# A change to a kernel

A Trainium2 kernel in Tile. Each change is traced through the code before it is run; then its result is given, and at the end why.

## The inputs

From the reference program:

~~~python
D_MODEL = 2048
BATCH = 1
SEQ = 256
DEPTH = 1
DEC_BATCH = 8
DEC_SEQ = 1
PAST_LEN = 1024
PAGE_SIZE = 128
MEM_LEN = 256
CHUNK = 128
G_GROUPS = 8
G_WIDTH = 768
G_GDIM = G_WIDTH // G_GROUPS
SWA_HEADS = 12
SWA_KV = 4
SWA_HD = 64
SWA_WIDTH = SWA_HEADS * SWA_HD
SWA_KV_WIDTH = SWA_KV * SWA_HD
WINDOW = 128
QBLOCK = 128
MEM_HEADS = 4
MEM_HD = 128
MEM_WIDTH = MEM_HEADS * MEM_HD
N_BRANCH = 3
D_FF = 5632
CONV_W = 3
EPS = 1e-6
N_IN = 2 * G_WIDTH + SWA_WIDTH + 2 * SWA_KV_WIDTH + MEM_WIDTH + N_BRANCH * D_MODEL
kernel_name = 'hybrid_gmlp_swa_mem_convffn_step'
_drawn_inputs = setup_inputs
def setup_inputs(seed: int = 0) -> dict:
    key = jax.random.key(seed)
    ks = jax.random.split(key, 32)
    def nrm(k, shape, scale):
        return jax.random.normal(k, shape, jnp.float32) * scale
    win_buf = min(WINDOW, PAST_LEN)
    return {
        'x_prompt': nrm(ks[0], (BATCH, SEQ, D_MODEL), 1.0),
        'x_sample': nrm(ks[1], (DEC_BATCH, DEC_SEQ, D_MODEL), 1.0),
        'cache_swa_k': nrm(ks[2], (DEPTH, DEC_BATCH, win_buf, SWA_KV, SWA_HD), 1.0),
        'cache_swa_v': nrm(ks[3], (DEPTH, DEC_BATCH, win_buf, SWA_KV, SWA_HD), 1.0),
        'cache_mem_k': nrm(ks[4], (DEPTH, DEC_BATCH, MEM_LEN, MEM_HEADS, MEM_HD), 1.0),
        'cache_mem_v': nrm(ks[5], (DEPTH, DEC_BATCH, MEM_LEN, MEM_HEADS, MEM_HD), 1.0),
        'state_conv': nrm(ks[6], (DEPTH, DEC_BATCH, CONV_W - 1, 2 * D_FF), 1.0),
        'mem_prompt': nrm(ks[7], (BATCH, MEM_LEN, D_MODEL), 1.0),
        'norm_mix_g': 1.0 + nrm(ks[8], (DEPTH, D_MODEL), 0.02),
        'w_in': nrm(ks[9], (DEPTH, D_MODEL, N_IN), D_MODEL ** -0.5),
        'gmlp_norm_g': 1.0 + nrm(ks[10], (DEPTH, G_WIDTH), 0.02),
        'gmlp_ws': nrm(ks[11], (DEPTH, G_GROUPS, CHUNK, CHUNK), 0.5 * CHUNK ** -0.5),
        'gmlp_bs': 1.0 + nrm(ks[12], (DEPTH, G_GROUPS, CHUNK), 0.02),
        'attn_sinks': nrm(ks[13], (DEPTH, SWA_HEADS), 0.5),
        'mem_norm_g': 1.0 + nrm(ks[14], (DEPTH, D_MODEL), 0.02),
        'w_mem_kv': nrm(ks[15], (DEPTH, D_MODEL, 2 * MEM_WIDTH), D_MODEL ** -0.5),
        'w_br_g': nrm(ks[16], (DEPTH, G_WIDTH, D_MODEL), G_WIDTH ** -0.5),
        'w_br_a': nrm(ks[17], (DEPTH, SWA_WIDTH, D_MODEL), SWA_WIDTH ** -0.5),
        'w_br_m': nrm(ks[18], (DEPTH, MEM_WIDTH, D_MODEL), MEM_WIDTH ** -0.5),
        'w_out': nrm(ks[19], (DEPTH, D_MODEL, D_MODEL), D_MODEL ** -0.5),
        'norm_ffn_g': 1.0 + nrm(ks[20], (DEPTH, D_MODEL), 0.02),
        'w_up': nrm(ks[21], (DEPTH, D_MODEL, 2 * D_FF), D_MODEL ** -0.5),
        'conv_w': nrm(ks[22], (DEPTH, CONV_W, 2 * D_FF), CONV_W ** -0.5),
        'conv_b': nrm(ks[23], (DEPTH, 2 * D_FF), 0.02),
        'w_down': nrm(ks[24], (DEPTH, D_FF, D_MODEL), D_FF ** -0.5),
        'final_norm_g': 1.0 + nrm(ks[25], (D_MODEL,), 0.02),
    }
def setup_inputs(seed=0):
    import zlib
    import numpy as np
    out = dict(_drawn_inputs(seed))
    spreads = {}
    factors = {'norm_mix_g': 2.766,
     'gmlp_norm_g': 21.27,
     'gmlp_bs': 21.907,
     'attn_sinks': 49.456,
     'mem_norm_g': 21.352,
     'norm_ffn_g': 8.039,
     'conv_b': 10.993,
     'final_norm_g': 20.107,
     'cache_mem_k': 5.028,
     'cache_mem_v': 4.705}
    for name, (base, spread) in spreads.items():
        noise = np.random.default_rng([zlib.crc32(name.encode()), seed]).standard_normal(out[name].shape)
        drawn = base * np.exp(spread * noise) if base else spread * noise
        out[name] = jnp.asarray(drawn.astype(out[name].dtype))
    for name, factor in factors.items():
        out[name] = (out[name] * factor).astype(out[name].dtype)
    return out
~~~

## The kernel

This version passes the check below. Parts that the changes do not touch are left out, as marked.

~~~python
import math
from contextlib import ExitStack
import concourse.bass as bass
import concourse.tile as tile
from concourse import mybir
from concourse.masks import make_identity
from concourse._compat import with_exitstack
F32 = mybir.dt.float32
F32R = mybir.dt.float32r
BF16 = mybir.dt.bfloat16
AF = mybir.ActivationFunctionType
ALU = mybir.AluOpType
AX = mybir.AxisListType
PSUM = bass.MemoryType.PSUM
D = 2048
NP = 256
NS = 8
NT = NP + NS
KB = D // 128
FF = 5632
FB = FF // 128
EPS = 1e-6
QS = 64 ** -0.5
# ... lines 24 to 30 left out
class InOrder:
    def __init__(self, tc, eng):
        self.tc, self.eng, self.prev = tc, eng, None
    def __getattr__(self, name):
        f = getattr(self.eng, name)
        def call(*a, **k):
            r = f(*a, **k)
            if self.prev is not None:
                self.tc.add_manual_dep(r.ins, self.prev.ins.name,
                                       mybir.DependencyInfo(mybir.DependencyClass.NoSync,
                                                            mybir.DependencyReason.DATA), reason="order")
            self.prev = r
            return r
        return call
@with_exitstack
def body(ctx, tc, x_prompt, x_sample, cache_swa_k, cache_swa_v, cache_mem_k, cache_mem_v, state_conv,
         mem_prompt, norm_mix_g, w_in, gmlp_norm_g, gmlp_ws, gmlp_bs, attn_sinks, mem_norm_g, w_mem_kv,
         w_br_g, w_br_a, w_br_m, w_out, norm_ffn_g, w_up, conv_w, conv_b, w_down, final_norm_g,
         slope_col,
         y_prompt, y_sample, o_kp, o_vp, o_ks, o_vs, o_mk, o_mv, o_gp, o_gs, o_cp, o_cs):
    nc = tc.nc
    V, S, T, Y, G = (InOrder(tc, e) for e in (nc.vector, nc.scalar, nc.tensor, nc.sync, nc.gpsimd))
    add_, mul_, sub_ = ALU.add, ALU.mult, ALU.subtract
    cst = ctx.enter_context(tc.tile_pool(name="cst", bufs=1))
    res = ctx.enter_context(tc.tile_pool(name="res", bufs=1))
# ... lines 56 to 66 stand in the diff
        assert slot > clock[0], (slot, clock[0])
        TL.setdefault(slot, []).append(fn)
    def later(n, fn):
        at(clock[0] + n, fn)
    def pump():
        clock[0] += 1
        for fn in TL.pop(clock[0], ()):
            fn()
# ... lines 75 to 128 stand in the diff
    gT = cst.tile([128, 64], F32, name="gT")
    cvT = cst.tile([128, 4, 88], F32, name="cvT")
    r_bc = cst.tile([128, NT], F32, name="r_bc")
# ... lines 132 to 195 stand in the diff
        V.tensor_copy(gT[:, 16:64], tp[:, 0:48])
# ... lines 197 to 203 stand in the diff
        los = [wp.tile([128, 512], F32R, name="wlo", tag="wlo", bufs=6) for _ in range(2)]
        vs = []
        for j in range(2):
            v = (raw[:, j, :n], his[j][:, :n], los[j][:, :n])
            if pairs:
                v = (v[0].rearrange("p (h i d) -> p h i d", h=2, i=3),) + tuple(
                    x.rearrange("p (i h d) -> p h i d", h=2, i=3) for x in v[1:])
            vs.append(v)
        for r, h, l in vs:
# ... lines 213 to 218 stand in the diff
        ws, nxt, pos = {}, 0, 0
        for i, (sp, fn) in enumerate(items):
# ... lines 221 to 252 stand in the diff
                    for j in range(2):
                        kb = 2 * kc + j
                        hi, lo = blk(ws[j][0], m), blk(ws[j][1], m)
                        T.matmul(o, lhsT=hi, rhs=ahi[:, kb, :], start=kb == 0, stop=False)
                        T.matmul(o, lhsT=hi, rhs=alo[:, kb, :], start=False, stop=False)
# ... lines 258 to 265 stand in the diff
            items.append(((lambda raw, kc=kc: load(raw, kc), 128 * nm, pairs), chunk(kc)))
    def wload(w, c0, n, r0=0):
        def load(raw, kc):
            a = r0 + 256 * kc
            Y.dma_start(raw[:, :, :n], w[a:a + 256, c0:c0 + n].rearrange("(j p) n -> p j n", p=128))
        return load
    def r_evac(name, b0, f=None):
        def evac(m, ps):
            if f is None:
                V.tensor_tensor(R[name][:, b0 + m, :], ps, r_bc, op=mul_)
            else:
                V.scalar_tensor_tensor(out=R[name][:, b0 + m, :], in0=ps, scalar=f, in1=r_bc, op0=mul_, op1=mul_)
        return evac
    win = w_in[0]
    def xab():
        return xhi, xlo
    def f6(name, dt=F32):
        R[name] = R["mix"].tile([128, 6, NT], dt, name=name, tag="f6", bufs=5)
        return R[name]
# ... lines 285 to 319 stand in the diff
        if i < 4:
            ml = M["ml", i] = R["me"].tile([128, 2, 512], F32, name="ml", tag="ml", bufs=2)
            Y.dma_start(ml, mem_prompt[0, :, 512 * i:512 * i + 512].rearrange("(t p) f -> p t f", p=128))
    def mem_prep(kc):
        me = R["me"]
        ml = M["ml", kc // 2][:, :, 256 * (kc % 2):256 * (kc % 2) + 256]
        tp = mis_t("mtp")
        for j in range(2):
            for tb in range(2):
                c = 256 * j + 128 * tb
                T.transpose(out=tp[:, c:c + 128], in_=ml[:, tb, 128 * j:128 * j + 128], identity=ident)
        mhi = me.tile([128, 2, 256], F32R, name="mhi", bufs=2)
        mlo = me.tile([128, 2, 256], F32R, name="mlo", bufs=2)
        g = [gT[:, 16 + 2 * kc + j:17 + 2 * kc + j] for j in range(2)]
        for j in range(2):
            S.activation(mhi[:, j, :], tp[:, 256 * j:256 * j + 256], AF.Copy, scale=g[j])
        for j in range(2):
            V.scalar_tensor_tensor(out=mlo[:, j, :], in0=tp[:, 256 * j:256 * j + 256], scalar=g[j], in1=mhi[:, j, :],
                                   op0=mul_, op1=sub_)
        junk = me.tile([128, 256], BF16, name="junk", bufs=1)
        for tb in range(2):
            S.activation(junk, ml[:, tb, :], AF.Square, accum_out=ssm[:, tb, kc:kc + 1])
        M[kc] = (mhi, mlo)
        if kc % 2:
            later(13, lambda: mem_load(kc // 2 + 2))
    def pre_m(kc):
        if kc == 0:
            f4("qmT")
            R["me"] = st_me.enter_context(tc.tile_pool(name="me", bufs=1, side="right"))
# ... lines 349 to 352 left out
    gemm(wload(win, 2816, 512), KB, 4, xab, r_evac("qmT", 0, MS), pre=pre_m)
    def mem_norm():
        vm = sm.tile([128, 2], F32, name="vm", bufs=1)
        def a():
            V.reduce_sum(vm, ssm, axis=AX.X)
            V.tensor_scalar(vm, vm, 1.0 / D, EPS, op0=mul_, op1=add_)
            M["n"] = inv_sqrt(rmm, vm, [128, 2])
            M["n"][0]()
        later(3, a)
        later(6, lambda: M["n"][1]())
    def mem_out(c):
        for tb in range(2):
            tr = slice(128 * tb, 128 * tb + 128)
            a = M["acc"][2 * c + tb]
            if c == 0:
                t = M["mk", tb] = R["me"].tile([128, 512], F32, name="mk", tag="ml", bufs=2)
            else:
                t = R["mv_tm"][:, tb, :]
            if tb == 0:
                V.tensor_scalar(t, a, rmm[:, tb:tb + 1], None, op0=mul_)
            else:
                S.activation(t, a, AF.Copy, scale=rmm[:, tb:tb + 1])
            M["o", c, tb] = ((o_mk, o_mv)[c][0, 0, tr].rearrange("t h d -> t (h d)"), t)
        def st():
            for tb in range(2):
                G.dma_start(*M["o", c, tb])
        later(3, st)
    def mk_trans(tb):
        tp = mis_t("mktp")
        mk = M["mk", tb]
        for h in range(4):
            T.transpose(out=tp[:, 128 * h:128 * h + 128], in_=mk[:, 128 * h:128 * h + 128], identity=ident)
        later(2, lambda: S.copy(R["mkT"][:, :, 128 * tb:128 * tb + 128], tp.rearrange("p (h t) -> p h t", h=4)))
    def mem_chunk(kc, c):
        def mm(ws):
            if kc == 0 and c == 0:
                M["acc"] = [acc_t("macc") for _ in range(4)]
            if c == 0 and kc < 7:
                mem_prep(kc + 1)
                if kc == 6:
                    mem_norm()
            mhi, mlo = M[kc]
            for j in range(2):
                hi, lo = ws[j]
                first, last = kc == 0 and j == 0, kc == 7 and j == 1
                for tb in range(2):
                    a = slice(128 * tb, 128 * tb + 128)
                    o = M["acc"][2 * c + tb]
                    T.matmul(o, lhsT=mhi[:, j, a], rhs=hi, start=first, stop=False)
                    T.matmul(o, lhsT=mhi[:, j, a], rhs=lo, start=False, stop=False)
                    T.matmul(o, lhsT=mlo[:, j, a], rhs=hi, start=False, stop=last)
                    if last and tb == 1:
                        mem_out(c)
                    pump()
        return mm
    for kc in range(8):
        for c in range(2):
            items.append(((lambda raw, kc=kc, c=c: wload(w_mem_kv[0], 512 * c, 512)(raw, kc), 512, False),
                          mem_chunk(kc, c)))
    def after_mem():
        f6("uT")
        f6("vT")
    act(after_mem)
    for c in range(2):
        gemm(wload(win, 384 * c, 384), KB, 3, xab, r_evac("uT", 3 * c))
    for c in range(2):
        gemm(wload(win, 768 + 384 * c, 384), KB, 3, xab, r_evac("vT", 3 * c))
    def plan():
        b0 = clock[0]
        def p(slot, fn, *a):
            at(b0 + slot, (lambda: fn(*a)) if a else fn)
        f6("oa_hi", F32R)
        f6("oa_lo", F32R)
# ... lines 426 to 432 left out
    def mem_closed():
        st_me.close()
        f4("om_hi", F32R)
        f4("om_lo", F32R)
    def conv_plan(p, b):
        sv = state_conv[0].rearrange("b r (n q i) -> q (b r) n i", q=4, i=32)
        st = {}
        def opening():
            s5 = st["p"] = st_s5.enter_context(tc.tile_pool(name="s5", bufs=1))
            st["crow"] = []
            for c in range(4):
                crow = s5.tile([88, 128], F32, name="crow", bufs=4)
                Y.dma_start(crow, (conv_w[0, c] if c < 3 else conv_b[0]).rearrange("(k p) -> k p", p=128))
                st["crow"].append(crow)
            for c in range(2):
                load(c)
        def load(c):
# ... lines 450 to 457 left out
        def rows(c, k):
# ... lines 459 to 480 left out
    def swa_plan(p, b):
        st, A, B = {}, {}, {}
# ... lines 483 to 503 left out
        def kv_tokens():
            kvT = R["kvT"]
# ... lines 506 to 532 left out
        def scores(t):
            q, half, i = heads[t]
            qT, kvT = R["qT"], R["kvT"]
# ... lines 536 to 539 left out
        def biased(t):
# ... lines 541 to 545 left out
            nm = A["nm", t] = sm.tile([128, 2], F32, name="nm")
# ... lines 547 to 549 left out
        def expd(t):
            q, half, i = heads[t]
            h = 6 * q + 3 * half + i
            s, nm = A["s", t], A.pop(("nm", t))
# ... lines 554 to 615 left out
        def load(n, src, b):
# ... lines 617 to 626 left out
            V.tensor_copy(KT[:, :, 128:129], R["kvT"][:, 0:2, 256 + b:257 + b])
# ... lines 628 to 633 left out
        def s_bias(k):
            sS = B["sS", k] = st["s"].tile([128, 129], F32, name="sS", tag="sS", bufs=2)
            V.scalar_tensor_tensor(out=sS, in0=st["Ds"], scalar=st["slc"], in1=B["ps"][:, 0:129], op0=mul_, op1=add_)
            nm = B["nm", k] = sm.tile([128, 1], F32, name="nm1")
            V.reduce_max(nm, sS, axis=AX.X)
            V.tensor_scalar(nm, nm, st["sinkc"], -1.0, op0=ALU.max, op1=mul_)
        def s_exp(k):
            sS, nm = B["sS", k], B["nm", k]
# ... lines 642 to 712 left out
    def mem_plan(p):
        A, st = {}, {}
# ... lines 715 to 721 left out
        def q_store():
            qs = st["k"].tile([8, 512], F32, name="qs")
# ... lines 724 to 744 left out
        def s_max():
            nm = A["nm"] = sm.tile([32, 1], F32, name="nm3", bufs=1)
# ... lines 747 to 755 left out
        def s_back():
            tp = A["st2"] = mis_t("stt2")
            for jb in range(2):
                T.transpose(out=tp[:, 32 * jb:32 * jb + 32], in_=A["pS"][:, 128 * jb:128 * jb + 128],
                            identity=ident[:32, :32])
# ... lines 761 to 809 left out
        def maxed(h):
            nm = A["nm", h] = sm.tile([128, 2], F32, name="nm2", bufs=2)
            V.reduce_max(nm, A["ps", h].rearrange("p (a b) -> p a b", a=2), axis=AX.X)
            V.tensor_scalar(nm, nm, -1.0, None, op0=mul_)
        def expd(h):
            p_ = A["p", h] = st["v"].tile([128, 2, 256], F32, name="p_", tag="p_", bufs=2)
            den = A["d", h] = sm.tile([128, 2], F32, name="den2", bufs=2)
            ps, nm = A.pop(("ps", h)), A["nm", h]
# ... lines 818 to 871 left out
    def gmlp_plan(p, b):
        st, A = {}, {}
# ... lines 874 to 907 left out
        def rows(tb):
            return (128, st["vg"][:, tb, :]) if tb < 2 else (8, st["vs"])
        def v_trans(tb, i):
            n, _ = rows(tb)
            tp = A["v", tb, i] = mis_t("vgtp")
            for k in range(4 - 2 * i):
                T.transpose(out=tp[:n, 128 * k:128 * k + 128], in_=R["vT"][:, 4 * i + k, 128 * tb:128 * tb + n],
                            identity=ident)
# ... lines 916 to 933 left out
        def mix(gp):
# ... lines 935 to 946 left out
        def m_trans(bp):
            tp = A["t", bp] = mis_t("mtp_")
            for k in range(2):
                for tb in range(2):
                    f = 128 * (2 * bp + k)
                    T.transpose(out=tp[:, 256 * k + 128 * tb:256 * k + 128 * tb + 128], in_=st["vg"][:, tb, f:f + 128],
                                identity=ident)
# ... lines 954 to 956 left out
        def s_mix():
            v = st["vs"].rearrange("p (g c) -> p g c", g=8)
            V.tensor_tensor(v, v, st["w00"].unsqueeze(2).to_broadcast([8, 8, 96]), op=mul_)
            V.tensor_tensor(v, v, st["b00"].unsqueeze(2).to_broadcast([8, 8, 96]), op=add_)
        def s_trans():
            tp = A["s"] = mis_t("astp")
            for k in range(6):
                T.transpose(out=tp[:, 8 * k:8 * k + 8], in_=st["vs"][:, 128 * k:128 * k + 128], identity=ident[:8, :8])
        def s_mul():
            V.tensor_tensor(R["uT"][:, :, 256:264], A.pop("s")[:, 0:48].rearrange("p (b t) -> p b t", b=6),
                            R["uT"][:, :, 256:264], op=mul_)
            f6("og_hi", F32R)
            f6("og_lo", F32R)
        def o_hi(i):
            k = slice(2 * i, 2 * i + 2)
            S.copy(R["og_hi"][:, k, :], R["uT"][:, k, :])
        def o_lo(i):
            k = slice(2 * i, 2 * i + 2)
            V.tensor_tensor(R["og_lo"][:, k, :], R["uT"][:, k, :], R["og_hi"][:, k, :], op=sub_)
# ... lines 976 to 985 left out
        for tb in range(3):
# ... lines 987 to 992 left out
        for tb in range(3):
            p(b + 29 + 2 * tb, v_norm, tb)
        p(b + 34, v_store)
        for gp in range(4):
            p(b + 36 + 2 * gp, mix, gp)
# ... lines 998 to 1007 left out
        p(b + 61, st_s1.close)
    def gates(gi):
        for br in range(3):
            def pre(kc, br=br):
                if kc == 0:
                    R["gt", gi, br] = R["gtp%d" % (gi % 2)].tile([128, 4, NT], F32, name="gt", tag="gt")
            def evac(m, ps, br=br):
                gt = R["gt", gi, br]
                V.tensor_tensor(gt[:, m, :], ps, r_bc, op=mul_)
                if m % 2:
                    later(2, lambda: S.activation(gt[:, m - 1:m + 1, :], gt[:, m - 1:m + 1, :], AF.Sigmoid))
            gemm(wload(win, 3328 + D * br + 512 * gi, 512), KB, 4, xab, evac, pre=pre)
    def wload_a(c0):
        def load(raw, kc):
            for j in range(2):
                q, i = (2 * kc + j) // 3, (2 * kc + j) % 3
                for half in range(2):
                    a = 64 * (6 * q + 3 * half + i)
                    Y.dma_start(raw[64 * half:64 * half + 64, j, :], w_br_a[0, a:a + 64, c0:c0 + 512])
        return load
    def open_gt():
        R["gtp1"] = st_gt.enter_context(tc.tile_pool(name="gtp1", bufs=3, side="right"))
    def open_merge():
        drain()
        st_pb.close()
        mg = st_mg.enter_context(tc.tile_pool(name="mg", bufs=1))
        R["m"] = (mg.tile([128, KB, NT], F32R, name="mghi"), mg.tile([128, KB, NT], F32R, name="mglo"))
# ... lines 1035 to 1038 left out
    def branch(gi):
        c0 = 512 * gi
        for br, (ld_, nk, nm) in enumerate(((wload(w_br_g[0], c0, 512), 6, "og"), (wload_a(c0), 6, "oa"),
                                            (wload(w_br_m[0], c0, 512), 4, "om"))):
            def evac(m, ps, br=br):
                g0, gt = R["gt", gi, 0], R["gt", gi, br]
                V.tensor_tensor(gt[:, m, :], ps, gt[:, m, :], op=mul_)
                if br:
                    later(2, lambda: V.tensor_tensor(g0[:, m, :], g0[:, m, :], gt[:, m, :], op=add_))
                if br == 2:
                    hi, lo = (x[:, 4 * gi + m, :] for x in R["m"])
                    later(3, lambda: S.copy(hi, g0[:, m, :]))
                    later(5, lambda: V.tensor_tensor(lo, g0[:, m, :], hi, op=sub_))
            gemm(ld_, nk, 4, lambda nm=nm: (R[nm + "_hi"], R[nm + "_lo"]), evac)
# ... lines 1053 to 1058 left out
    def square(kb):
        if kb == 0:
            S.activation(ssum, xT[:, kb, :], AF.Square)
            return ssum
        sq = sm.tile([128, NT], F32, name="sq", tag="sq", bufs=4)
        S.activation(sq, xT[:, kb, :], AF.Square)
        return sq
    def open_xg():
        R["xg"] = (res.tile([128, KB, NT], F32R, name="xg_hi", tag="xhi"),
                   res.tile([128, KB, NT], F32R, name="xg_lo", tag="xlo"))
    act(open_xg)
    def out_evac(gi):
        def evac(m, ps):
            kb = 4 * gi + m
            x = xT[:, kb, :]
            hi, lo = (t[:, kb, :] for t in R["xg"])
            g = gT[:, 32 + kb:33 + kb]
            V.tensor_tensor(x, ps, x, op=add_)
            def one():
                S.activation(hi, x, AF.Copy, scale=g)
                sq = square(kb)
                if kb:
                    later(2, lambda: G.tensor_tensor(ssum, ssum, sq, op=add_))
                later(2, lambda: V.scalar_tensor_tensor(out=lo, in0=x, scalar=g, in1=hi, op0=mul_, op1=sub_))
            later(1, one)
        return evac
# ... lines 1085 to 1094 stand in the diff
        st_mix.close()
        ff = R["ff"] = ctx.enter_context(tc.tile_pool(name="ff", bufs=1))
        R["a"] = (ff.tile([128, 24, NT], F32R, name="ahi"), ff.tile([128, 24, NT], F32R, name="alo"))
        R["C"] = [ff.tile([128, 4, 32], F32, name="C%d" % i) for i in range(2)]
        R["CT"] = ff.tile([128, 88, 32], F32, name="CT")
        for c in R["C"]:
            G.memset(c, 0.0)
    act(open_ff)
    def taps(n0, ab, st, a0):
        H, t = st["H", ab], st[ab]
        def bias(m):
            n = n0 + m
            S.activation(t[:, m, :], H[:, m, 2:], AF.Identity, scale=cvT[:, 2, n:n + 1], bias=cvT[:, 3, n:n + 1])
        def tap(m, i):
            n = n0 + m
            V.scalar_tensor_tensor(out=t[:, m, 0:256], in0=H[:, m, i:256 + i], scalar=cvT[:, i, n:n + 1],
                                   in1=t[:, m, 0:256], op0=mul_, op1=add_)
        def rows():
            V.tensor_tensor(t[:, :, 256:264], t[:, :, 256:264], P8[:, n0:n0 + 4, :], op=add_)
            G.tensor_copy(R["C"][ab][:, :, 0:10], H[:, :, 256:266])
        def turn():
            V.transpose(R["CT"][:, n0:n0 + 4, :].rearrange("p n i -> p (n i)"),
                        R["C"][ab].rearrange("p n i -> p (n i)"))
        for m in range(4):
            later(1 + 4 * m, lambda m=m: bias(m))
            later(3 + 4 * m, lambda m=m: tap(m, 1))
            later(5 + 4 * m, lambda m=m: tap(m, 0))
        later(18, rows)
        later(21, turn)
        if ab == 0:
# ... lines 1125 to 1127 left out
        for c in range(2):
            o, a = slice(2 * c, 2 * c + 2), slice(a0 + 2 * c, a0 + 2 * c + 2)
            later(20 + 2 * c, lambda o=o: V.tensor_tensor(t[:, o, :], st[0][:, o, :], t[:, o, :], op=mul_))
            later(22 + 2 * c, lambda o=o, a=a: S.copy(ahi[:, a, :], t[:, o, :]))
            later(24 + 2 * c, lambda o=o, a=a: V.tensor_tensor(alo[:, a, :], t[:, o, :], ahi[:, a, :], op=sub_))
    def conv_group(gq, half):
        f0 = 4 * gq if half == 0 else 24 + 4 * gq
        st = {}
        for ab in range(2):
            n0 = f0 + FB * ab
            def pre(kc, ab=ab):
                if kc == 0:
                    st["H", ab] = R["ff"].tile([128, 4, NT + 2], F32, name="H", bufs=2)
                    G.memset(st["H", ab][:, :, 0:2], 0.0)
                    st[ab] = R["ff"].tile([128, 4, NT], F32, name="t", bufs=3)
            def evac(m, ps, n0=n0, ab=ab):
                V.tensor_tensor(st["H", ab][:, m, 2:], ps, r2_bc, op=mul_)
                if m == 3:
                    taps(n0, ab, st, 4 * gq)
            gemm(wload(w_up[0], 128 * n0, 512), KB, 4, lambda: R["xg"], evac, pre=pre)
    def conv_out(half):
        cp = o_cp[0, 0].rearrange("r (n q i) -> q r n i", q=4, i=32)
        cs = o_cs[0, :, 1, :].rearrange("b (n q i) -> q b n i", q=4, i=32)
        f0, n = ((0, 24), (24, 20))[half]
        def part(q, ab):
            ns = slice(f0 + FB * ab, f0 + FB * ab + n)
            G.dma_start(cp[q][:, ns, :], R["CT"][32 * q:32 * q + 2, ns, :])
            G.dma_start(cs[q][:, ns, :], R["CT"][32 * q + 2:32 * q + 10, ns, :])
        for q in range(4):
            for ab in range(2):
                later(4 + 10 * (2 * q + ab), lambda q=q, ab=ab: part(q, ab))
    last_sq = []
    def down(gi, half, nk):
        def pre(kc):
            if kc == 0 and half == 1 and gi == 0:
                R["y"] = res.tile([128, 2, D], F32, name="y_tm", tag="xhi")
            if kc == (nk - 4) // 2 and gi == 0:
# ... lines 1165 to 1171 stand in the diff
            kb = 4 * gi + m
            x = xT[:, kb, :]
            V.tensor_tensor(x, ps, x, op=add_)
            if half == 0:
                return
            yg, g = R["yg"], gT[:, 48 + kb:49 + kb]
            def one():
                sq = square(kb)
                if gi == 3 and m > 1:
                    last_sq.append(sq)
                elif kb:
                    later(2, lambda: G.tensor_tensor(ssum, ssum, sq, op=add_))
                V.tensor_scalar(yg[:, m, :], x[:, 0:NP], g, None, op0=mul_)
                if gi == 3 and m == 0:
                    R["yt"] = [mis_t("ytp") for _ in range(2)]
                if gi == 3 and m < 2:
                    later(3, lambda: y_block(m))
            if gi == 3:
                one()
            else:
                later(1, one)
            if m == 3 and gi < 3:
                for tb in range(2):
                    later(6 + 3 * tb, lambda tb=tb: y_trans(gi, yg, tb))
        gemm(wload(w_down[0], 512 * gi, 512, r0=3072 * half), nk, 4, lambda: R["a"], evac, pre=pre)
    def y_trans(gi, yg, tb):
        tp = mis_t("ytp")
        for m in range(4):
            T.transpose(out=tp[:, 128 * m:128 * m + 128], in_=yg[:, m, 128 * tb:128 * tb + 128], identity=ident)
        dst = R["y"][:, tb, 512 * gi:512 * gi + 512]
        later(2, lambda: V.tensor_copy(dst, tp) if tb else S.copy(dst, tp))
    def y_block(m):
        for tb in range(2):
            T.transpose(out=R["yt"][tb][:, 128 * m:128 * m + 128], in_=R["yg"][:, m, 128 * tb:128 * tb + 128],
                        identity=ident)
# ... lines 1207 to 1215 left out
    ygs = R["ff"].tile([128, NS, KB], F32, name="ygs")
    sbs = R["ff"].tile([128, NS, KB], F32, name="sbs")
    sas = R["ff"].tile([128, NS], F32, name="sas")
    yss = R["ff"].tile([128, 128], F32, name="yss")
    nts = [acc_t("nt") for _ in range(3)]
    nv = sm.tile([128, 3], F32, name="nv_", tag="nv_", bufs=2)
    ry = sm.tile([128, 3], F32, name="ry", bufs=1)
    q2, q3 = last_sq
    def sums(q, start, stop):
        for tb in range(2):
            T.matmul(nts[tb][:, 0:1], lhsT=q[:, 128 * tb:128 * tb + 128], rhs=ones[:, 0:1], start=start, stop=stop)
    def row(t):
        return t.unsqueeze(2).to_broadcast([128, NS, KB])
    V.tensor_tensor(sas, ssum[:, NP:], q2[:, NP:], op=add_)
    V.tensor_tensor(sbs, row(sas), row(q3[:, NP:]), op=add_)
    V.tensor_tensor(ygs.rearrange("p b k -> p k b"), xT[:, :, NP:], gT[:, 48:64].unsqueeze(2).to_broadcast([128, KB, NS]),
                    op=mul_)
    sums(ssum, True, False)
# ... lines 1234 to 1236 left out
    T.matmul(nts[2][:, 0:1], lhsT=sbs.rearrange("p b k -> p (b k)"), rhs=ones[:, 0:1], start=True, stop=True)
    y_block(3)
    yst = mis_t("ystp")
    T.transpose(out=yst[:, 0:128], in_=ygs.rearrange("p b k -> p (b k)"), identity=ident)
    for i in range(3):
        V.tensor_scalar(nv[:, i:i + 1], nts[i][:, 0:1], 1.0 / D, EPS, op0=mul_, op1=add_)
    for f in inv_sqrt(ry, nv, [128, 3]):
        f()
    def block(k, tb):
        c = slice(512 * k, 512 * k + 512)
        return y_tm[:, tb, c], R["yt"][tb] if k == 3 else y_tm[:, tb, c], ry[:, tb:tb + 1], y_prompt[
            0, 128 * tb:128 * tb + 128, c]
    def by_v(k, tb):
        d, src, r, o = block(k, tb)
        V.tensor_scalar(d, src, r, None, op0=mul_)
        Y.dma_start(o, d)
    def by_s(k, tb):
        d, src, r, o = block(k, tb)
        S.activation(d, src, AF.Copy, scale=r)
        Y.dma_start(o, d)
# ... lines 1257 to 1265 left out
    Y.dma_start(y_sample.rearrange("b o (k f) -> (b o k) f", f=128), yss)
_INS = ['x_prompt', 'x_sample', 'cache_swa_k', 'cache_swa_v', 'cache_mem_k', 'cache_mem_v', 'state_conv',
        'mem_prompt', 'norm_mix_g', 'w_in', 'gmlp_norm_g', 'gmlp_ws', 'gmlp_bs', 'attn_sinks', 'mem_norm_g',
# ... lines 1269 to 1273 left out
def kernel(**inputs):
# ... lines 1275 to 1279 left out
    def add(name, a):
        arrays[f"in_{name}_dram"] = a
        args.append(nc.dram_tensor(f"in_{name}_dram", a.shape, mybir.dt.from_np(a.dtype), kind="ExternalInput").ap())
    for name in _INS:
        add(name, np.ascontiguousarray(inputs[name]))
# ... lines 1285 to 1288 left out
    add("slope_col", sc)
    for i, shape in enumerate(_OUTS):
        args.append(nc.dram_tensor(f"out_{i}_dram", shape, F32, kind="ExternalOutput").ap())
# ... lines 1292 to 1295 left out
~~~

## The check

Each version is built for the chip and then run in the instruction-level simulator with its race detector on. The run must end, and the outputs must be finite and agree with the reference within bounds. A version can fail by a data race, a semaphore race, a deadlock, NaN or inf, wrong values, a read of memory that it has not written, or a refusal by the build. The simulator fills memory that was never written with NaN and refuses most reads of bytes that still belong to an earlier tile. Tile gives a tile its slot at its first write; tiles of one tag take their slots in the order in which the code first writes them, while other ready work may be reordered; a deadlock over slots is found when the kernel is built.

## Change 1, to the kernel above

~~~diff
--- before.py
+++ after.py
@@ -56,11 +56,12 @@
     wp = ctx.enter_context(tc.tile_pool(name="wp", bufs=3))
     sm = ctx.enter_context(tc.tile_pool(name="sm", bufs=4))
     psA = ctx.enter_context(tc.tile_pool(name="psA", bufs=4, space=PSUM))
-    psM = ctx.enter_context(tc.tile_pool(name="psM", bufs=4, space=PSUM))
+    st_px = ExitStack()
+    banks = {"mis": st_px.enter_context(tc.tile_pool(name="psX", bufs=2, space=PSUM))}
     def acc_t(name="acc"):
         return psA.tile([128, 512], F32, name=name, tag="acc")
     def mis_t(name="mis"):
-        return psM.tile([128, 512], F32, name=name, tag="mis")
+        return banks["mis"].tile([128, 512], F32, name=name, tag="mis")
     TL = {}
     clock = [0]
     def at(slot, fn):
@@ -75,54 +76,46 @@
     def drain():
         while TL:
             pump()
+    def newton(dst, y, t, v):
+        V.scalar_tensor_tensor(out=t, in0=y, scalar=-0.5, in1=y, op0=mul_, op1=mul_)
+        V.tensor_tensor(t, t, v, op=mul_)
+        V.scalar_tensor_tensor(out=dst, in0=t, scalar=1.5, in1=y, op0=add_, op1=mul_)
     def inv_sqrt(dst, v, shape):
         y = sm.tile(shape, F32, name="rs_y", tag="rs_y%d" % shape[1], bufs=2)
         t = sm.tile(shape, F32, name="rs_t", tag="rs_t%d" % shape[1], bufs=2)
         def a():
-            S.activation(y, v, AF.Sqrt)
-        def b():
-            V.reciprocal(y, y)
-            V.scalar_tensor_tensor(out=t, in0=y, scalar=-0.5, in1=y, op0=mul_, op1=mul_)
-            V.tensor_tensor(t, t, v, op=mul_)
-            V.scalar_tensor_tensor(out=dst, in0=t, scalar=1.5, in1=y, op0=add_, op1=mul_)
-        return a, b
-    def token_norm(srcs, out):
+            S.activation(y, v, AF.Ln)
+            S.activation(y, y, AF.Exp, scale=-0.5)
+        return a, lambda: newton(dst, y, t, v)
+    def token_norm(src, dst):
         st = {}
         def a():
             tp = st["tp"] = mis_t("ntp")
-            for tb in range(3):
-                np_ = 128 if tb < 2 else 8
-                for i, q in enumerate(srcs):
-                    T.matmul(tp[:np_, tb:tb + 1], lhsT=q[:, 128 * tb:128 * tb + np_], rhs=ones[:, 0:1],
-                             start=i == 0, stop=i == len(srcs) - 1)
-            v = st["v"] = sm.tile([128, 3], F32, name="nv_", tag="nv_", bufs=2)
-            G.memset(v, 1.0)
+            T.matmul(tp[:, :NT], lhsT=ones, rhs=src, start=True, stop=True)
         def b():
-            tp, v = st["tp"], st["v"]
-            V.tensor_scalar(v[:, 0:2], tp[:, 0:2], 1.0 / D, EPS, op0=mul_, op1=add_)
-            V.tensor_scalar(v[:8, 2:3], tp[:8, 2:3], 1.0 / D, EPS, op0=mul_, op1=add_)
-            st["f"] = inv_sqrt(out, v, [128, 3])
-            st["f"][0]()
-        return a, b, lambda: st["f"][1]()
-    def spread(r, dst):
-        st = {}
-        def a():
-            dg = st["dg"] = sm.tile([128, NT], F32, name="dg", tag="sq", bufs=4)
-            V.tensor_scalar(dg[:, 0:128], ident, r[:, 0:1], None, op0=mul_)
-            V.tensor_scalar(dg[:, 128:256], ident, r[:, 1:2], None, op0=mul_)
-            V.tensor_scalar(dg[:8, 256:264], ident[:8, :8], r[:8, 2:3], None, op0=mul_)
-        def b():
-            tp, dg = mis_t("stp"), st["dg"]
-            T.matmul(tp[:, 0:256], lhsT=ones, rhs=dg[:, 0:256], start=True, stop=True)
-            T.matmul(tp[:, 256:264], lhsT=ones[:8, :], rhs=dg[:8, 256:264], start=True, stop=True)
-            V.tensor_copy(dst, tp[:, :NT])
-        return a, b
+            v = st["v"] = sm.tile([128, NT], F32, name="nvb", tag="sq", bufs=4)
+            y = st["y"] = sm.tile([128, NT], F32, name="nyb", tag="sq", bufs=4)
+            V.tensor_scalar(v, st["tp"][:, :NT], 1.0 / D, EPS, op0=mul_, op1=add_)
+            S.activation(y, v, AF.Ln)
+            S.activation(y, y, AF.Exp, scale=-0.5)
+        def c():
+            newton(dst, st["y"], dst, st["v"])
+        return a, b, c
+    st_ld = ExitStack()
+    ld = st_ld.enter_context(tc.tile_pool(name="ld", bufs=1, side="right"))
+    xls = [ld.tile([128, 2, 256], F32, name="xl%d" % i) for i in range(8)]
+    xs = ld.tile([128, 128], F32, name="xs")
+    gm = ld.tile([128, 128], F32, name="gm")
+    grow = ld.tile([48, 128], F32, name="grow")
+    ones = cst.tile([128, 128], F32, name="ones")
+    G.memset(ones, 1.0)
+    G.memset(gm, 0.0)
+    S.dma_start(gm[0:16, :], norm_mix_g[0].rearrange("(k p) -> k p", p=128))
+    S.dma_start(xs, x_sample.rearrange("b o (k f) -> (b o k) f", f=128))
     ident = cst.tile([128, 128], F32, name="ident")
     make_identity(nc, ident)
-    ones = cst.tile([128, 128], F32, name="ones")
-    G.memset(ones, 1.0)
     warm = cst.tile([128, 1], F32, name="warm")
-    S.activation(warm, ones[:, 0:1], AF.Sqrt)
+    S.activation(warm, ones[:, 0:1], AF.Ln)
     xT = res.tile([128, KB, NT], F32, name="xT")
     xhi = res.tile([128, KB, NT], F32R, name="xhi", tag="xhi")
     xlo = res.tile([128, KB, NT], F32R, name="xlo", tag="xlo")
@@ -132,64 +125,82 @@
     r2_bc = cst.tile([128, NT], F32, name="r2_bc")
     P8 = cst.tile([128, 88, 8], F32, name="P8")
     ssum = cst.tile([128, NT], F32, name="ssum")
-    rx = cst.tile([128, 3], F32, name="rx")
     ST = cst.tile([128, 2, 32], F32, name="ST")
     pTs = cst.tile([128, 2, 32], F32, name="pTs")
     ssm = cst.tile([128, 2, 8], F32, name="ssm")
     rmm = cst.tile([128, 2], F32, name="rmm")
-    R, M, held = {}, {}, {}
-    st_ld, st_mix, st_pb, st_me, st_gt, st_s2, st_s2p, st_s3k, st_s3v, st_s1, st_s5, st_mg = (
-        ExitStack() for _ in range(12))
-    ld = st_ld.enter_context(tc.tile_pool(name="ld", bufs=1))
-    xls = [ld.tile([128, 2, 256], F32, name="xl%d" % i) for i in range(8)]
-    xs = ld.tile([8, D], F32, name="xs")
-    gm = ld.tile([16, 128], F32, name="gm")
-    grow = ld.tile([48, 128], F32, name="grow")
+    R, M = {}, {}
+    st_mix, st_pb, st_me, st_gt, st_s2, st_s2p, st_s3k, st_s3v, st_s1, st_s5, st_mg = (
+        ExitStack() for _ in range(11))
+    NP_ = slice(0, NP)
+    NS_ = slice(NP, NT)
     def x_load(i):
         Y.dma_start(xls[i], x_prompt[0, :, 256 * i:256 * i + 256].rearrange("(t p) f -> p t f", p=128))
-        if i == 0:
-            Y.dma_start(gm, norm_mix_g[0].rearrange("(k p) -> k p", p=128))
-            Y.dma_start(xs, x_sample[:, 0, :])
         if i == 7:
             for j, g in enumerate((mem_norm_g[0], norm_ffn_g[0], final_norm_g)):
                 Y.dma_start(grow[16 * j:16 * j + 16, :], g.rearrange("(k p) -> k p", p=128))
-    def x_parts(k0):
-        if k0 == 0:
-            tp = mis_t("gtp")
-            T.transpose(out=tp[:, 0:16], in_=gm, identity=ident[:16, :16])
-            V.tensor_copy(gT[:, 0:16], tp[:, 0:16])
-        xl = xls[k0 // 2]
-        tps = []
+    def x_trans(i):
+        tp = mis_t("xtp")
         for j in range(2):
-            kb = k0 + j
-            tp = mis_t("xtp")
-            js = slice(128 * j, 128 * j + 128)
-            T.transpose(out=tp[:, 0:128], in_=xl[:, 0, js], identity=ident)
-            T.transpose(out=tp[:, 128:256], in_=xl[:, 1, js], identity=ident)
-            T.transpose(out=tp[:, 256:264], in_=xs[:, 128 * kb:128 * kb + 128], identity=ident[:8, :8])
-            tps.append(tp[:, :NT])
-        for j in range(2):
-            S.activation(xhi[:, k0 + j, :], tps[j], AF.Copy, scale=gT[:, k0 + j:k0 + j + 1])
-        for j in range(2):
-            V.scalar_tensor_tensor(out=xlo[:, k0 + j, :], in0=tps[j], scalar=gT[:, k0 + j:k0 + j + 1],
-                                   in1=xhi[:, k0 + j, :], op0=mul_, op1=sub_)
-        return tps
-    def x_kept(k0, tps):
-        S.copy(xT[:, k0, :], tps[0])
-        V.tensor_copy(xT[:, k0 + 1, :], tps[1])
-        sq = [sm.tile([128, NT], F32, name="sq", tag="sq", bufs=4) if k0 + j else ssum for j in range(2)]
-        S.activation(sq[0], tps[0], AF.Square)
-        if k0 < KB - 2:
-            G.tensor_tensor(sq[1], xT[:, k0 + 1, :], xT[:, k0 + 1, :], op=mul_)
+            for t in range(2):
+                c = 256 * j + 128 * t
+                T.transpose(out=tp[:, c:c + 128], in_=xls[i][:, t, 128 * j:128 * j + 128], identity=ident)
+        return tp
+    def x_hi(E, k, tp):
+        g, src = gT[:, k:k + 1], tp[:, 256 * (k % 2):256 * (k % 2) + 256]
+        if E is S:
+            S.activation(xhi[:, k, NP_], src, AF.Copy, scale=g)
         else:
-            S.activation(sq[1], tps[1], AF.Square)
-        E = G if k0 < KB - 2 else V
-        if k0:
-            E.tensor_tensor(ssum, ssum, sq[0], op=add_)
-        E.tensor_tensor(ssum, ssum, sq[1], op=add_)
-    def x_pair(k0):
-        if k0 < KB:
-            x_kept(k0, x_parts(k0))
+            V.tensor_scalar(xhi[:, k, NP_], src, g, None, op0=mul_)
+    def x_lo(k, tp):
+        V.scalar_tensor_tensor(out=xlo[:, k, NP_], in0=tp[:, 256 * (k % 2):256 * (k % 2) + 256], scalar=gT[:, k:k + 1],
+                               in1=xhi[:, k, NP_], op0=mul_, op1=sub_)
+    def x_kept(i, tp):
+        pair = tp.rearrange("p (j t) -> p j t", j=2)
+        V.tensor_copy(xT[:, 2 * i:2 * i + 2, NP_], pair)
+        sq = ld.tile([128, 512], F32, name="sqx", bufs=2)
+        S.activation(sq, tp, AF.Square)
+        def add():
+            if i == 0:
+                G.tensor_tensor(ssum[:, NP_], sq[:, 0:256], sq[:, 256:512], op=add_)
+            else:
+                for j in range(2):
+                    G.tensor_tensor(ssum[:, NP_], ssum[:, NP_], sq[:, 256 * j:256 * j + 256], op=add_)
+        later(1, add)
+    def x_pair(i):
+        tp = x_trans(i)
+        for k in (2 * i, 2 * i + 1):
+            x_hi(S, k, tp)
+        for k in (2 * i, 2 * i + 1):
+            x_lo(k, tp)
+        later(1, lambda: x_kept(i, tp))
+    def x_start():
+        wake = acc_t("wake")
+        for _ in range(8):
+            T.matmul(wake[:, 0:128], lhsT=ones, rhs=ones, start=True, stop=True)
+        tx = mis_t("xstp")
+        T.transpose(out=tx[:, 128:256], in_=gm, identity=ident)
+        tp = x_trans(0)
+        T.transpose(out=tx[:, 0:128], in_=xs, identity=ident)
+        for _ in range(8):
+            T.matmul(wake[:, 0:128], lhsT=ones, rhs=ones, start=True, stop=True)
+        rows = tx[:, 0:128].rearrange("p (b k) -> p k b", k=KB)
+        gx = ld.tile([128, KB, NS], F32, name="gx")
+        V.tensor_copy(gT[:, 0:16], tx[:, 128:144])
+        x_hi(S, 0, tp)
+        V.tensor_tensor(gx, rows, gT[:, 0:16].unsqueeze(2).to_broadcast([128, KB, NS]), op=mul_)
+        V.tensor_copy(xT[:, :, NS_], rows)
+        S.copy(xhi[:, :, NS_], gx)
+        x_lo(0, tp)
+        V.tensor_tensor(xlo[:, :, NS_], gx, xhi[:, :, NS_], op=sub_)
+        def second():
+            x_hi(V, 1, tp)
+            x_lo(1, tp)
+        def kept():
+            x_kept(0, tp)
+            G.tensor_tensor(gx, xT[:, :, NS_], xT[:, :, NS_], op=mul_)
+            later(4, lambda: V.reduce_sum(ssum[:, NS_], gx.rearrange("p k b -> p b k"), axis=AX.X))
+        return second, kept
     def gains():
         tp = mis_t("gtp")
         T.transpose(out=tp[:, 0:48], in_=grow, identity=ident[:48, :48])
@@ -197,7 +208,7 @@
     items = []
     def act(fn):
         items.append((None, fn))
-    def split(load, n, pairs):
+    def split(load, n, pairs, between=None):
         raw = wp.tile([128, 2, 512], F32, name="raw", tag="raw", bufs=4)
         load(raw)
         his = [wp.tile([128, 512], F32R, name="whi", tag="whi", bufs=6) for _ in range(2)]
@@ -213,6 +224,8 @@
             S.copy(h, r)
         for r, h, l in vs:
             V.tensor_tensor(l, r, h, op=sub_)
+            if between and r is vs[0][0]:
+                between()
         return list(zip(his, los))
     def run():
         chunks = [i for i, it in enumerate(items) if it[0]]
@@ -221,32 +234,29 @@
             if sp is None:
                 fn()
                 continue
-            look = pos + (0 if pos == 0 else 1 if pos < 4 else 2)
+            look = pos + (1 if pos < 4 else 2)
             while nxt < len(chunks) and nxt <= look:
+                between = None
                 if nxt == 0:
-                    wake = mis_t("wake")
-                    for _ in range(5):
-                        T.matmul(wake[:, 0:128], lhsT=ones, rhs=ones, start=True, stop=True)
                     x_load(0)
-                    held["x"] = x_parts(0)
-                    for _ in range(3):
-                        T.matmul(wake[:, 0:128], lhsT=ones, rhs=ones, start=True, stop=True)
-                ws[chunks[nxt]] = split(*items[chunks[nxt]][0])
+                    between, kept = x_start()
+                    at(3, kept)
+                ws[chunks[nxt]] = split(*items[chunks[nxt]][0], between=between)
                 nxt += 1
-                if nxt < 8:
-                    x_load(nxt)
+                if 2 <= nxt < 9:
+                    x_load(nxt - 1)
             fn(ws.pop(i))
             pos += 1
     def blk(t, m):
         return t[:, 128 * m:128 * m + 128]
-    def gemm(load, nkb, nm, ab, evac, pairs=False, pre=None, mid=None, banks=None):
+    def gemm(load, nkb, nm, ab, evac, pairs=False, pre=None):
         st = {}
         def chunk(kc):
             def mm(ws):
                 if pre:
                     pre(kc)
                 if kc == 0:
-                    st["acc"] = banks() if banks else [acc_t() for _ in range(nm)]
+                    st["acc"] = [acc_t() for _ in range(nm)]
                 ahi, alo = ab()
                 for m in range(nm):
                     o = st["acc"][m][:, :NT]
@@ -258,8 +268,6 @@
                         T.matmul(o, lhsT=lo, rhs=ahi[:, kb, :], start=False, stop=kb == nkb - 1)
                     if kc == nkb // 2 - 1:
                         evac(m, o)
-                    if mid and m == 0:
-                        mid(kc)
                     pump()
             return mm
         for kc in range(nkb // 2):
@@ -285,35 +293,49 @@
     def f4(name, dt=F32):
         R[name] = R["mix"].tile([128, 4, NT], dt, name=name, tag="f4", bufs=3)
         return R[name]
-    def pre_q0(kc):
-        if kc == 0:
-            x_kept(0, held.pop("x"))
-            x_pair(2)
-    def open_mix():
-        st_ld.close()
-        R["mix"] = st_mix.enter_context(tc.tile_pool(name="mix", bufs=1))
-        pb = st_pb.enter_context(tc.tile_pool(name="pb", bufs=1))
-        R["kvT"] = pb.tile([128, 4, NT], F32, name="kvT")
-        R["mkT"] = pb.tile([128, 4, 256], F32, name="mkT")
-        R["mv_tm"] = pb.tile([128, 2, 512], F32, name="mv_tm")
-        f6("qT")
-        for m in range(3):
-            r_evac("qT", 0, QS)(m, held[m])
-    def x_norm():
-        a, b, c = token_norm([ssum], rx)
-        d, e = spread(rx, r_bc)
-        later(1, a)
-        later(2, b)
-        later(5, c)
-        later(5, d)
-        later(8, e)
-        later(9, gains)
-        later(10, open_mix)
-    gemm(wload(win, 1536, 384), KB, 3, xab, held.__setitem__, pairs=True, pre=pre_q0,
-         mid=lambda kc: kc and x_pair(2 * kc + 2))
-    act(x_norm)
-    gemm(wload(win, 1536 + 384, 384), KB, 3, xab, r_evac("qT", 3, QS), pairs=True,
-         banks=lambda: [acc_t(), mis_t("acc_"), mis_t("acc_")])
+    R["mix"] = st_mix.enter_context(tc.tile_pool(name="mix", bufs=1))
+    pb = st_pb.enter_context(tc.tile_pool(name="pb", bufs=1))
+    R["kvT"] = pb.tile([128, 4, NT], F32, name="kvT")
+    R["mkT"] = pb.tile([128, 4, 256], F32, name="mkT")
+    R["mv_tm"] = pb.tile([128, 2, 512], F32, name="mv_tm")
+    f6("qT")
+    qs = {}
+    def q_chunk(kc, h):
+        parts = ((0, 0), (1, 0), (0, 1))
+        triple = [(m, j, p) for m in range(3) for j in range(2) for p in parts]
+        def mm(ws):
+            if kc == 0 and h == 0:
+                qs["ws"] = ws
+                qs["acc"] = [acc_t() for _ in range(4)] + [
+                    banks["mis"].tile([128, 512], F32, name="acc_", tag="acc_") for _ in range(2)]
+                todo = [(ws, 0, m, 0, p) for p in parts for m in range(3)]
+            elif kc == 0:
+                todo = [(w, g, m, j, p) for w, g, j in ((ws, 1, 0), (qs.pop("ws"), 0, 1), (ws, 1, 1)) for m in range(3)
+                        for p in parts]
+            else:
+                todo = [(ws, h, *t) for t in triple]
+            for w, g, m, j, (a, b) in todo:
+                last = kc == 7 and (j, a, b) == (1, 0, 1)
+                o = qs["acc"][3 * g + m][:, :NT]
+                T.matmul(o, lhsT=blk(w[j][b], m), rhs=xab()[a][:, 2 * kc + j, :], start=kc + j + a + b == 0, stop=last)
+                if last:
+                    r_evac("qT", 3 * g, QS)(m, o)
+                qs["n"] = qs.get("n", 0) + 1
+                if qs["n"] % 6 == 0:
+                    pump()
+            if kc == 7 and h == 1:
+                st_px.close()
+                banks["mis"] = ctx.enter_context(tc.tile_pool(name="psM", bufs=4, space=PSUM))
+        return mm
+    for kc in range(8):
+        for h in range(2):
+            items.append(((lambda raw, kc=kc, h=h: wload(win, 1536 + 384 * h, 384)(raw, kc), 384, True), q_chunk(kc, h)))
+    for i in range(1, 8):
+        at(5 * i - 3, lambda i=i: x_pair(i))
+    for slot, f in zip((37, 38, 41), token_norm(ssum, r_bc)):
+        at(slot, f)
+    at(52, gains)
+    at(54, st_ld.close)
     gemm(wload(win, 2304, 512), KB, 4, xab, r_evac("kvT", 0))
     act(lambda: plan())
     def mem_load(i):
@@ -1085,10 +1107,8 @@
     for gi in range(4):
         gemm(wload(w_out[0], 512 * gi, 512), KB, 4, lambda: R["m"], out_evac(gi))
     def open_ff():
-        a, b, c = token_norm([ssum], rx)
-        d, e = spread(rx, r2_bc)
-        later(3, lambda: S.activation(warm, ones[:, 0:1], AF.Sqrt))
-        for f, n in ((a, 7), (b, 9), (c, 12), (d, 13), (e, 16)):
+        later(3, lambda: S.activation(warm, ones[:, 0:1], AF.Ln))
+        for n, f in zip((7, 9, 12), token_norm(ssum, r2_bc)):
             later(n, f)
         st_mg.close()
         st_gt.close()
@@ -1165,7 +1185,7 @@
                 drain()
                 conv_out(half)
             if kc == 2 and half == 1 and gi == 3:
-                S.activation(warm, ones[:, 0:1], AF.Sqrt)
+                S.activation(warm, ones[:, 0:1], AF.Ln)
             if kc == 0 and half == 1:
                 R["yg"] = R["ff"].tile([128, 4, NP], F32, name="yg", bufs=2)
         def evac(m, ps):
~~~

### Trace

1. Hunks in order.
   - Pools: `psM` (4 banks) becomes `psX` with `bufs=2`, held in `banks["mis"]`.
   - Norm: `inv_sqrt` goes from Sqrt and reciprocal to Ln and Exp. `token_norm` becomes one ones-matmul over `ssum` and writes `r_bc`/`r2_bc` directly. `spread` and `rx` go.
   - Load: pool `ld` moves to the right side. `xs` is [128,128], `gm` is [128,128], and `sqx` and `gx` are new.
   - x path: `x_trans`, `x_hi`, `x_lo`, `x_start` are new, and `x_kept` and `x_pair` are rewritten.
   - `split` gains `between`. `run` changes the lookahead and the `x_load` index. `gemm` loses `mid` and `banks`.
   - The two q gemms become `q_chunk` with six accumulators (four tag `acc`, two tag `acc_`). `psX` closes and `psM` opens. Fixed slots are set with `at`.
   - `open_ff` and the two warm-ups are adapted.

2. PSUM count. `psA` holds 4 banks. `psX` has tags `mis` and `acc_`, each with two one-bank slots, so 4. The total is 8 of 8. When `psM` opens, `psX` has been closed by the preceding line, giving 4 + 4 again.

3. Clock of the q phase. `pump()` runs every 6 matmuls. Position 0 issues 9 matmuls (clock 1) and position 1 issues 27 (36 in all, clock 6). Every later position issues 18, so position p ends at clock 3(p+1), and position 15 ends at 48 with 288 matmuls. The old two gemms gave 24 + 24 = 48, so `plan` still sees the same base.

4. Are x blocks made before use? `x_pair(i)` sits at slot 5i-3: 2, 7, 12, ..., 32. Chunk kc starts at clock 6kc: 6, 12, ..., 42. At i=2, 7 precedes 12; at i=7, 32 precedes 42. For kc=0, position 0 uses only j=0, written by `x_hi(S, 0, tp)` and `x_lo(0, tp)`. Block 1 is written by `second`, called from `between` inside the first split, before any q matmul. The sample columns of all 16 blocks come from `S.copy(xhi[:, :, NS_], gx)` and the matching `xlo` subtraction. All are traced earlier than their reads.

5. Are the x loads traced before `x_pair`? At pos 0, `look` is 1: chunk 0 triggers `x_load(0)`. After chunk 1, `nxt` is 2 and `x_load(1)` runs. `x_load(i)` follows the split of chunk i, which is at pos i-1 or earlier. `x_pair(1)` runs inside position 1, `x_pair(2)` at clock 7 in position 2, and `x_pair(7)` at 32 in position 10. `x_load(7)` runs when chunk 7 is split, around pos 5, and also fills `grow`, read by `gains` at 52. Closed.

6. Sample layout. `xs` row is 16b+k, so after the transpose the column is 16b+k. `rearrange("p (b k) -> p k b", k=KB)` gives [128,16,8], matching `xT[:, :, NS_]`. `gm` is zeroed in full before the DMA of rows 0 to 15, so the 128-row transpose reads written data, and `tx[:, 128:144]` holds the 16 gains.

7. Order of the first trips for `ssum`. Slot 3 holds `kept` (registered in `run` before any pump), then `x_kept(1)` appended during slot 2. Slot 4 therefore runs add 0, which writes `ssum[:, NP_]`, and then add 1. Could add 1 come first and read NaN? No: the append order and the in-order `G` wrapper fix it. The sample part is squared by `G` at 3 and reduced at 7 by `V.reduce_sum`, whose view puts k innermost. The last add is at 34. `token_norm` reads at 37, so all 264 columns are written.

8. Norm values. A ones [128,128] times `ssum` [128,264] gives each token's sum on all partitions, and 264 fp32 columns fit one bank. `newton(dst, y, dst, v)` computes dst = -0.5y², dst·v, then (dst+1.5)·y. Each is elementwise at the same address, so aliasing `t` with `dst` is harmless. Exp(-0.5·Ln v) is v^-0.5, and the Newton step squares the table error away: the Trainium skill (ScalarE: Activation LUTs) budgets exp at 400 ULP, a relative error near 5e-5, hence about 1e-9 before rounding. `r_bc` is written at 41. The first q evacuation is in position 14, which starts at 42.

9. Accumulation flags. `start=kc + j + a + b == 0` is true only for block 0 with hi·hi. For g=0 in position 0 the list is p-outer, so each m starts with (0,0). For g=1 the j=0 entries come before j=1. g=0 then continues with j=1 and no start. Each of the six groups has its own bank, so no start clears another's bits. In kc=7, `(j, a, b) == (1, 0, 1)` is the last entry of each m, and evacuation follows it. Outputs go to `qT` blocks 3g+m. The three parts are hi·hi, lo·hi and hi·lo, as in `gemm`.

10. Slots, `mis` with two: `tx`, then the x_start `tp`. `x_pair(1)` at 2 takes `tx`'s slot, whose last reader `V.tensor_copy(xT[:, :, NS_], rows)` is already traced. `x_pair(2)` at 7 takes `tp`'s, read last at 3. From then on, each tile is finished one slot after its creation. The norm tile at 37 follows pair 7's last read at 33. No wait points forward.

11. Slots, `acc`: `wake`, then q 0 to 3. The fourth q tile reuses `wake`, whose last access is a TensorE matmul issued before it. The kvT tiles wait for q evacuations already traced. `whi`/`wlo` have six each, which is three chunks. Chunk 0's weights are kept until position 1, and chunk 3 is split at pos 2, after their last use. From pos 4 onward the lookahead of 2 keeps exactly three chunks live. `sqx` has two: tiles 0 and 1 both arise at slot 3, are released at 4, and tile 2 comes at 8. `sq` takes `v` and `y` out of four. Could a slot wait depend on a later instruction of the same ordered engine? In each case the releasing instruction is earlier in the trace, so no cycle forms.

12. SBUF space. `ld` is 16384 + 1536 + 4096 + 512 = 22528 bytes and now overlaps `mix` (5·6336 + 3·4224 = 44352) and `pb` (12416 in the printed lines). With `res` 50688, `wp` 40960 (from the printed tags), and `cst` and `sm` near 20 KB, the sum is about 190 KB against 208 KiB usable. `ld` closes at 54, in the kvT gemm (48 to 80). `me` opens on the right only after that.

13. Legality. GpSimd touches only `sq`, `ssum`, `gx`, `xT` and memsets, all SBUF. VectorE operations have one PSUM tensor each. `x_kept` reads a bank from both VectorE and ScalarE. The Trainium skill (PSUM) says two engines in one bank and quadrant collide even when both read, but both accesses go through one tile and are serialised by its bank tracking. The `gm` memset and DMA overlap on one tile and are ordered as tracked accesses.

14. Removed names. `held`, `rx`, `spread`, `mid` and the `banks` argument have no remaining use in printed lines; left-out lines cannot be judged. `open_ff` runs the norm at +7, +9, +12. The last `ssum` add is at about +3, and `r2_bc` is first read by an evacuation after 28 or more pumps. The remaining `inv_sqrt` callers keep the pair of callables, and the final `nv` columns are fully written.

15. Weighing. No step leaves a fault. The riskiest new accesses are the first add into `ssum` and the 2-slot `mis` rotation. The first closes by `at(3, kept)` being registered before slot 2 appends `x_kept(1)`, and the second by `later(1, lambda: x_kept(i, tp))`. The forecast is that the version passes, with residual doubt over left-out lines and space.

Verdict before the run: it passes the check (chance of passing: 83 in 100).

### Result

The version passed the check. It also gave the right result on a Trainium2 chip.

## Why change 1 passed

A near version produced NaN or inf:

~~~text
NonfiniteError: xtp_322 has 32768 nan elements, 100%
~~~

From that version to this one:

~~~diff
--- before.py
+++ after.py
@@ -244,6 +244,6 @@
                 ws[chunks[nxt]] = split(*items[chunks[nxt]][0], between=between)
                 nxt += 1
-                if nxt % 2 == 0 and nxt < 16:
-                    x_load(nxt // 2)
+                if 2 <= nxt < 9:
+                    x_load(nxt - 1)
             fn(ws.pop(i))
             pos += 1
~~~

The easiest place to break is the order in which each `x_load(i)` and the `x_pair(i)` that reads `xls[i]` are traced. `at(5 * i - 3, ...)` fixes `x_pair` at slots 2, 7, 12, 17, 22, 27 and 32. Position p (p from 2) starts at clock 3p. When its matmuls start, `nxt` is 2, 3, 4, 5 at positions 0 to 3 and p+3 from position 4.

With `if 2 <= nxt < 9: x_load(nxt - 1)`, `x_load(3)` is traced at position 2 (clock 6), before slot 12. `x_load(7)` comes at position 5 (clock 15), before slot 32.

The near version loaded block i at `nxt` equal to 2i. `x_load(3)` then waited for `nxt` 6, in position 4, traced after the pump to 12 that closes position 3. `x_load(6)` (position 9, slot 27) and `x_load(7)` (position 11, slot 32) were late too.

The transposes of pair 3 thus read a tile with no write before them, and the simulator's NaN fill reached `xtp`. The message names only `xtp_322`. That this is pair 3, and that its 32768 elements are one [128, 256] half read by `x_hi`, is likely.

The deciding rule, which the near run bears out, is that dependencies follow trace order, so a load traced after its reader does not feed it.

The trace in hindsight. The forecast was right. Step 5 decided it: it placed `x_load(i)` after the split of chunk i, at position i-1 or earlier, and `x_load(7)` near position 5, ahead of slot 32. Recounted, this holds for all seven loads.

Step 15 ranked other accesses as riskiest; the near run points to step 5.

Step 8: "hence about 1e-9" is false from its own 5e-5. One Newton step leaves 1.5·e², about 3.8e-9, still harmless. That step also took no error for Ln.

The pass shows that the space of step 12 suffices, though not that its total is exact, and it settles for this run the doubt over left-out lines in step 14. Step 12's total rested on a rough figure for `cst` and `sm`.

To carry over. When loads are issued by a chunk counter and their readers by fixed clock slots, tabulate for every block the position and clock of the load against the reader's slot, including the trips where the lookahead changes.
